# A change to a kernel

A Trainium2 kernel in Tile for eight cores. Each change is traced through the code before it is run; then its result is given, and at the end why.

## The inputs

From the reference program:

~~~python
D_MODEL = 1024
BATCH = 1
SEQ = 256
DEPTH = 1
MEM_LEN = 256
W_A = D_MODEL
A_CONV = 3
W_B = D_MODEL
B_CONV = 31
X_HEADS = 4
X_HEAD_DIM = D_MODEL // X_HEADS
W_X = X_HEADS * X_HEAD_DIM
N_BRANCH = 3
N_IN = 3 * W_A + 2 * W_B + W_X + N_BRANCH * D_MODEL
SPLITS = [W_A, 2 * W_A, 3 * W_A, 3 * W_A + 2 * W_B, 3 * W_A + 2 * W_B + W_X]
N_GROUPS = 4
EXPERTS_PER_GROUP = 8
N_EXPERTS = N_GROUPS * EXPERTS_PER_GROUP
TOP_K_IN_GROUP = 2
D_FF_EXPERT = D_MODEL // 2
EPS = 1e-6
kernel_name = "hybrid_gated_conv_xattn_hmoe"
_drawn_inputs = setup_float32
def setup_float32(seed: int = 0) -> dict:
    key = jax.random.key(0)
    ks = jax.random.split(key, 26)
    f32 = jnp.float32
    nrm = lambda k, shape, scale: jax.random.normal(k, shape, f32) * scale
    L, D = DEPTH, D_MODEL
    return {
        "x": nrm(ks[0], (BATCH, SEQ, D), 1.0),
        "mem": nrm(ks[1], (BATCH, MEM_LEN, D), 1.0),
        "mix_norm_g": 1.0 + nrm(ks[2], (L, D), 0.02),
        "mem_norm_g": 1.0 + nrm(ks[3], (L, D), 0.02),
        "w_in": nrm(ks[4], (L, D, N_IN), D ** -0.5),
        "b_gate": nrm(ks[5], (L, N_BRANCH * D), 0.02),
        "conv_a_w": nrm(ks[6], (L, A_CONV, W_A), A_CONV ** -0.5),
        "w_out_a": nrm(ks[7], (L, W_A, D), W_A ** -0.5),
        "b_glu": nrm(ks[8], (L, 2 * W_B), 0.02),
        "conv_b_w": nrm(ks[9], (L, B_CONV, W_B), B_CONV ** -0.5),
        "conv_b_b": nrm(ks[10], (L, W_B), 0.02),
        "ln_b_g": 1.0 + nrm(ks[11], (L, W_B), 0.02),
        "ln_b_b": nrm(ks[12], (L, W_B), 0.02),
        "w_out_b": nrm(ks[13], (L, W_B, D), W_B ** -0.5),
        "b_out_b": nrm(ks[14], (L, D), 0.02),
        "w_kv": nrm(ks[15], (L, D, 2 * W_X), D ** -0.5),
        "w_out_x": nrm(ks[16], (L, W_X, D), W_X ** -0.5),
        "w_o": nrm(ks[17], (L, D, D), D ** -0.5),
        "ffn_norm_g": 1.0 + nrm(ks[18], (L, D), 0.02),
        "w_group": nrm(ks[19], (L, D, N_GROUPS), D ** -0.5),
        "b_group": nrm(ks[20], (L, N_GROUPS), 0.01),
        "w_router": nrm(ks[21], (L, D, N_EXPERTS), D ** -0.5),
        "b_router": nrm(ks[22], (L, N_EXPERTS), 0.01),
        "w_gate_up": nrm(ks[23], (L, N_EXPERTS, D, 2 * D_FF_EXPERT), D ** -0.5),
        "w_down": nrm(ks[24], (L, N_EXPERTS, D_FF_EXPERT, D), D_FF_EXPERT ** -0.5),
        "final_norm_g": 1.0 + nrm(ks[25], (D,), 0.02),
    }
def setup_float32(seed=0):
    import zlib
    import numpy as np
    out = dict(_drawn_inputs(seed))
    spreads = {}
    factors = {'mem_norm_g': 8.0,
     'b_gate': 5.542,
     'b_glu': 2.888,
     'conv_b_b': 2.955,
     'ln_b_g': 28.153,
     'ln_b_b': 24.594,
     'b_out_b': 19.254,
     'b_group': 50.04,
     'b_router': 36.1,
     'final_norm_g': 7.851,
     'ffn_norm_g': 6.869}
    for name, (base, spread) in spreads.items():
        noise = np.random.default_rng([zlib.crc32(name.encode()), seed]).standard_normal(out[name].shape)
        drawn = base * np.exp(spread * noise) if base else spread * noise
        out[name] = jnp.asarray(drawn.astype(out[name].dtype))
    for name, factor in factors.items():
        out[name] = (out[name] * factor).astype(out[name].dtype)
    return out
def setup_inputs():
    return {k: jnp.asarray(v).astype(jnp.bfloat16) for k, v in setup_float32(0).items()}
~~~

## The kernel

This version passes the check below. Lines that stand in the diff are not repeated here, as marked.

~~~python
import concourse.bass as bass
from concourse import mybir
from concourse.masks import make_identity, make_upper_triangular
BF = mybir.dt.bfloat16
F16 = mybir.dt.float16
F32 = mybir.dt.float32
ALU = mybir.AluOpType
ACTF = mybir.ActivationFunctionType
AX = mybir.AxisListType
EPS = 1e-6
CAP = 64
BIG = 1e30
NT = 20
def input_shard_spec():
    eight = ("core_a", "core_b", "hbm")
    return {
        "w_gate_up": (None, eight, None, None),
        "w_down": (None, eight, None, None),
        "conv_b_w": (None, None, eight),
        "conv_a_w": (None, None, eight),
        "conv_b_b": (None, eight),
        "ln_b_g": (None, eight),
        "ln_b_b": (None, eight),
        "b_out_b": (None, eight),
        "w_out_a": (None, None, eight),
        "w_out_b": (None, None, eight),
        "w_out_x": (None, None, eight),
        "w_o": (None, None, eight),
        "w_group": (None, eight, None),
        "w_router": (None, eight, None),
    }
def kernel(tc, ins, outs):
    nc = tc.nc
    with (
        tc.sbuf_pool(name="moe", bufs=1) as mp,
        tc.sbuf_pool(name="keep", bufs=1) as kp,
# ... lines 37 to 43 stand in the diff
    out = outs[0]
    G = [list(range(8))]
    V, S, P, T, D = nc.vector, nc.scalar, nc.gpsimd, nc.tensor, nc.sync
    cur = []
    nbank = [0]
    def sb(shape, dt, name, tag=None, bufs=None):
        kw = {"bufs": bufs} if bufs else {}
# ... lines 51 to 57 stand in the diff
    cur.append(first.__enter__())
    raw = sb([128, 4, 1024], BF, "raw")
# ... lines 60 to 75 stand in the diff
    make_identity(nc, idb[:])
    P.dma_start(out=vsB[16:24], in_=rows128("mem_norm_g"))
# ... lines 78 to 84 stand in the diff
    warm = keep([128, 1], F32, "warm")
    S.activation(warm[:], zw[:, 0:1], ACTF.Tanh)
    pid = D.partition_id()
    pidt = T.partition_id()
# ... lines 89 to 109 stand in the diff
    w_av = wload("w_av", wi, c128, 128)
# ... lines 111 to 254 stand in the diff
    S.activation(thg[:], thg[:], ACTF.Tanh, bias=hb[:, 0:1], scale=0.5)
    V.tensor_tensor(vb[:], ps_v[:, 0:256], rB[:], ALU.mult)
    V.tensor_scalar(vb[:], vb[:], col(8), None, ALU.add)
    V.scalar_tensor_tensor(up[:, 30:286], thg[:], 1.0, vb[:], ALU.add, ALU.mult)
    u2 = sb([128, 2, 286], F16, "u2")
    S.copy(u2[:, 0], up[:])
# ... lines 261 to 294 stand in the diff
    st = sb([128, 4], F32, "st")
# ... lines 296 to 323 stand in the diff
    kk = sb([128, 2, 2, 256], F16, "kk")
# ... lines 325 to 336 stand in the diff
    lv = sb([128, 2], F32, "lv")
    V.tensor_tensor(lv[:], sr[:, 0:2], sr[:, 0:2], ALU.mult)
    V.tensor_tensor(lv[:], sr[:, 2:4], lv[:], ALU.subtract)
    V.tensor_scalar(lv[:], lv[:], 0.0, EPS, ALU.max, ALU.add)
    rsq(lv[:])
# ... lines 342 to 375 stand in the diff
    pr = sb([128, 2, 256], F16, "pr")
# ... lines 377 to 406 stand in the diff
        for m in range(2):
# ... lines 408 to 437 stand in the diff
    ps_yx = bank()
    XAv = XA[:].rearrange("p (d th) h (b t) -> p d b h th t", th=2, b=2)
    for h in range(2):
        for d in range(4):
            for b in range(2):
                T.matmul(ps_yx[:, 0:256], w_ox[:, 2 * d + b], XAv[:, d, b, h], start=(h == 0 and d == 0 and b == 0), stop=(h == 1 and d == 3 and b == 1))
    ps_ya = proj(w_oa, [A])
    mx_ = sb([128, 256], F32, "mx_", "k32")
    V.tensor_tensor(mx_[:], ps_yx[:, 0:256], sg[2][:], ALU.mult)
    V.tensor_tensor(mb[:], mb[:], mx_[:], ALU.add)
    ma = sb([128, 256], F32, "ma", "q32")
    V.tensor_tensor(ma[:], ps_ya[:, 0:256], sg[0][:], ALU.mult)
    V.tensor_tensor(ma[:], ma[:], mb[:], ALU.add)
# ... lines 451 to 478 stand in the diff
    ps_l = bank()
# ... lines 480 to 513 stand in the diff
    V.tensor_tensor(
        em[:].rearrange("p a (g e) -> p a g e", g=4),
        lg[:, :, 4:36].rearrange("p a (g e) -> p a g e", g=4),
        pen[:].unsqueeze(3).to_broadcast([128, 2, 4, 8]), ALU.add)
    top = sb([128, 2, 8], F32, "top")
    for a in range(2):
        V.max(top[:, a], em[:, a])
    mask = sb([128, 2, 32], F16, "mask")
    V.tensor_tensor(mask[:], em[:], top[:, :, 1:2].to_broadcast([128, 2, 32]), ALU.is_ge)
    ps_p = bank()
    T.matmul(ps_p[:, 0:32], ut[:], mask[:, 0], start=True, stop=True)
    T.matmul(ps_p[:, 32:64], ut[:], mask[:, 1], start=True, stop=False)
# ... lines 526 to 549 stand in the diff
    wsum = sb([128, 2], F32, "wsum")
    V.tensor_reduce(wsum[:], we[:], AX.X, ALU.add)
    V.tensor_tensor(wsum[:], wsum[:], gs[:], ALU.mult)
    V.reciprocal(wsum[:], wsum[:])
# ... lines 554 to 637 stand in the diff
~~~

## The check

Each version is built for the chip and then run in the instruction-level simulator with its race detector on. The run must end, and the outputs must be finite and agree with the reference within bounds. A version can fail by a data race, a semaphore race, a deadlock, NaN or inf, wrong values, a read of memory that it has not written, or a refusal by the build. The simulator fills memory that was never written with NaN and refuses most reads of bytes that still belong to an earlier tile. Tile gives a tile its slot at its first write; tiles of one tag take their slots in the order in which the code first writes them, while other ready work may be reordered; a deadlock over slots is found when the kernel is built.

## Change 1, to the kernel above

~~~diff
--- before.py
+++ after.py
@@ -37,7 +37,7 @@
         tc.psum_pool(name="ps", bufs=1) as pp,
     ):
         E = mybir.EngineType
-        with tc.manual_schedule(engines={E.PE, E.Activation, E.DVE}):
+        with tc.manual_schedule(engines={E.PE, E.Activation, E.DVE, E.Pool, E.SP}):
             body(tc, ins, outs, mp, kp, pp)
 def body(tc, ins, outs, mp, kp, pp):
     nc = tc.nc
@@ -51,7 +51,7 @@
         return cur[-1].tile(shape, dt, name=name, tag=tag or name, **kw)
     def keep(shape, dt, name):
         return kp.tile(shape, dt, name=name)
-    def bank(tag="mm", bufs=5, dt=F32):
+    def bank(tag="mm", bufs=6, dt=F32):
         nbank[0] += 1
         return pp.tile([128, 512 if dt == F32 else 1024], dt, name=f"b{nbank[0]}", tag=tag, bufs=bufs)
     first = tc.sbuf_pool(name="first", bufs=1)
@@ -60,16 +60,17 @@
     xt, mt = raw[:, 0:2], raw[:, 2:4]
     xs = ins["x"][0].rearrange("(a p) d -> p a d", p=128)
     ms = ins["mem"][0].rearrange("(a p) d -> p a d", p=128)
+    def rows128(nm):
+        return ins[nm][0].rearrange("(j p) -> j p", p=128)
     vsA = sb([8, 128], BF, "vsA")
     vsB = sb([55, 128], BF, "vsB")
     vsC = sb([39, 128], BF, "vsC")
     S.dma_start(out=xt[:, 0], in_=xs[:, 0])
-    S.dma_start(out=xt[:, 1], in_=xs[:, 1])
-    def rows128(nm):
-        return ins[nm][0].rearrange("(j p) -> j p", p=128)
-    D.dma_start(out=vsA[:], in_=rows128("mix_norm_g"))
+    D.dma_start(out=xt[:, 1], in_=xs[:, 1])
+    S.dma_start(out=vsA[:], in_=rows128("mix_norm_g"))
     D.dma_start(out=vsB[24:55], in_=ins["conv_b_w"][0])
-    D.dma_start(out=vsB[0:16], in_=rows128("b_glu"))
+    S.dma_start(out=vsB[0:16], in_=rows128("b_glu"))
+    D.dma_start(out=vsC[12:36], in_=rows128("b_gate"))
     neg = keep([128, 2], F32, "neg")
     P.memset(neg[:], -0.5)
     idb = keep([128, 128], BF, "idb")
@@ -78,7 +79,6 @@
     P.dma_start(out=vsC[0:8], in_=rows128("ffn_norm_g"))
     for i, nm in enumerate(("conv_b_b", "ln_b_g", "ln_b_b", "b_out_b")):
         P.dma_start(out=vsC[8 + i:9 + i], in_=ins[nm][:, :])
-    P.dma_start(out=vsC[12:36], in_=rows128("b_gate"))
     P.dma_start(out=vsC[36:39], in_=ins["conv_a_w"][0])
     zw = keep([128, 512], BF, "zw")
     V.memset(zw[:], 0.0)
@@ -89,21 +89,24 @@
     pidv = V.partition_id()
     wi = ins["w_in"][0].rearrange("(k p) n -> p k n", p=128)
     wkv = ins["w_kv"][0].rearrange("(k p) n -> p k n", p=128)
+    paced = []
+    def ld(o, i):
+        paced.append(D.dma_start(out=o, in_=i))
     def wload(name, src, off, n):
         t = sb([128, 8, n], BF, name)
-        D.dma_start(out=t[:], in_=src[:, :, bass.ds(off, n)])
+        ld(t[:], src[:, :, bass.ds(off, n)])
         return t
     def wload0(name):
         t = sb([128, 8, 128], BF, name)
-        D.dma_start(out=t[:], in_=ins[name][0].rearrange("(k p) n -> p k n", p=128))
+        ld(t[:], ins[name][0].rearrange("(k p) n -> p k n", p=128))
         return t
     c128 = pid * 128
     head = pid // 2
     w_gl = sb([128, 2, 8, 128], BF, "w_gl")
-    D.dma_start(out=w_gl[:, 0], in_=wi[:, :, bass.ds(c128 + 4096, 128)])
-    D.dma_start(out=w_gl[:, 1], in_=wi[:, :, bass.ds(c128 + 3072, 128)])
+    ld(w_gl[:, 0], wi[:, :, bass.ds(c128 + 4096, 128)])
+    ld(w_gl[:, 1], wi[:, :, bass.ds(c128 + 3072, 128)])
     w_gg, w_gv = w_gl[:, 0], w_gl[:, 1]
-    D.dma_start(out=mt, in_=ms)
+    ld(mt, ms)
     w_q = wload("w_q", wi, head * 256 + 5120, 256)
     w_k = wload("w_k", wkv, head * 256, 256)
     w_v = wload("w_v", wkv, head * 256 + 1024, 256)
@@ -111,144 +114,122 @@
     w_gc = wload("w_gc", wi, c128 + 2048, 128)
     w_gb = wload("w_gb", wi, c128 + 1024, 128)
     w_g = [wload(f"w_g{b}", wi, c128 + 6144 + 1024 * b, 128) for b in range(3)]
-    w_oa = wload0("w_out_a")
     w_ob = wload0("w_out_b")
     w_ox = wload0("w_out_x")
+    w_oa = wload0("w_out_a")
     w_o = wload0("w_o")
     xo = sb([128, 2, 128], BF, "xo")
     D.dma_start(out=xo[:], in_=xs[:, :, bass.ds(c128, 128)])
     wr = sb([128, 36], BF, "wr")
     D.dma_start(out=wr[:, 0:4], in_=ins["w_group"][0])
     D.dma_start(out=wr[:, 4:36], in_=ins["w_router"][0])
-    rows = keep([1, 1064], BF, "rows")
+    rows = keep([1, 296], BF, "rows")
     D.dma_start(out=rows[:, 0:4], in_=ins["b_group"][:, :])
     D.dma_start(out=rows[:, 4:36], in_=ins["b_router"][:, :])
-    D.dma_start(out=rows[:, 40:1064], in_=ins["final_norm_g"][:].unsqueeze(0))
-    gu, dn, moe_dmas = [], [], []
+    D.dma_start(out=rows[:, 40:168], in_=ins["final_norm_g"][:].unsqueeze(0)[:, bass.ds(c128, 128)])
+    D.dma_start(out=rows[:, 168:296], in_=ins["ffn_norm_g"][:, bass.ds(c128, 128)])
+    gu, dn = [], []
     for e in range(4):
         gu.append(mp.tile([128, 8, 1024], BF, name=f"gu{e}"))
         dn.append(mp.tile([128, 4, 1024], BF, name=f"dn{e}"))
-    def mload(dst, src, n):
-        for q in range(n):
-            moe_dmas.append(D.dma_start(out=dst[:, 2 * q:2 * q + 2], in_=src[:, 2 * q:2 * q + 2]))
-    for pr_ in range(2):
-        for e in (2 * pr_, 2 * pr_ + 1):
-            mload(gu[e], ins["w_gate_up"][0, e].rearrange("(k p) n -> p k n", p=128), 4)
-        for e in (2 * pr_, 2 * pr_ + 1):
-            mload(dn[e], ins["w_down"][0, e].rearrange("(k p) n -> p k n", p=128), 2)
+    for q in range(2):
+        for e in (2 * q, 2 * q + 1):
+            src = ins["w_gate_up"][0, e].rearrange("(k p) n -> p k n", p=128)
+            for i in range(4):
+                ld(gu[e][:, 2 * i:2 * i + 2], src[:, 2 * i:2 * i + 2])
+        for e in (2 * q, 2 * q + 1):
+            src = ins["w_down"][0, e].rearrange("(k p) n -> p k n", p=128)
+            for i in range(2):
+                ld(dn[e][:, 2 * i:2 * i + 2], src[:, 2 * i:2 * i + 2])
     dep = mybir.DependencyInfo(mybir.DependencyClass.Sync, mybir.DependencyReason.DATA)
-    for i in range(3, len(moe_dmas)):
-        tc.add_manual_dep(moe_dmas[i].ins, moe_dmas[i - 3].ins.name, dep, reason="pace")
+    for i in range(3, len(paced)):
+        tc.add_manual_dep(paced[i].ins, paced[i - 3].ins.name, dep, reason="pace")
     id32 = keep([128, 128], F32, "id32")
     make_identity(nc, id32[:])
     idf = keep([128, 128], F16, "idf")
     make_identity(nc, idf[:])
-    ones = keep([128, 128], F16, "ones")
-    P.memset(ones[:], 1.0)
-    onesb = keep([1, 128], BF, "onesb")
-    P.memset(onesb[:], 1.0)
-    up = sb([128, 286], F32, "up")
-    P.memset(up[:, 0:30], 0.0)
-    ga = sb([128, 258], F32, "ga")
-    P.memset(ga[:, 0:2], 0.0)
-    pay32 = keep([128, 2, 64], F32, "pay")
-    P.memset(pay32[:], 0.0)
-    fin32 = keep([128, 2, 68], F32, "fin")
-    P.memset(fin32[:], 0.0)
-    ut = keep([128, 128], F16, "ut")
-    make_upper_triangular(nc, ut[:], val=1.0, diag=False)
-    iot = keep([128, CAP], F32, "iot")
-    P.iota(iot[:], pattern=[[1, CAP]], base=1, channel_multiplier=0, allow_small_or_imprecise_dtypes=True)
     def rsq(t):
         P.tensor_tensor(t, t, neg[:], ALU.pow)
-    def gather(src, dst, pat="R p f -> S p R f"):
-        with tc.collective(replica_groups=G, shared_outs=[dst], sems=1) as cc:
-            (r,) = cc.sems
-            inc = cc.remote_dma_broadcast_einops(dst, src, remote_sem=r, repeat=pat)
-            cc.wait_inc(r, inc, acquire=[dst])
-    def gather2(srcs, dsts):
-        with tc.collective(replica_groups=G, shared_outs=[d[:] for d in dsts], sems=2) as cc:
-            rs_ = cc.sems
-            incs = [cc.remote_dma_broadcast_einops(d[:], s_, remote_sem=r, repeat="R p f -> S p R f") for s_, d, r in zip(srcs, dsts, rs_)]
-            for d, r, inc in zip(dsts, rs_, incs):
-                cc.wait_inc(r, inc, acquire=[d[:]])
-    wps = bank()
-    for i in range(5):
-        T.matmul(wps[:], zw[:, 0:128], zw[:], start=True, stop=True)
+    def collective(dsts):
+        cm = tc.collective(replica_groups=G, shared_outs=[d[:] for d in dsts], sems=len(dsts))
+        return cm, cm.__enter__()
+    def bcast(cc, i, src, dst, pat="R p f -> S p R f", **kw):
+        cc.wait_later = getattr(cc, "wait_later", [])
+        kw = kw or {"repeat": pat}
+        inc = cc.remote_dma_broadcast_einops(dst[:], src, remote_sem=cc.sems[i], **kw)
+        cc.wait_inc(cc.sems[i], inc, acquire=[dst[:]])
+    sta = sb([128, 8, 4], F32, "sta")
+    cm1, cc1 = collective([sta])
+    def burn(n, src=None):
+        ps = bank("tp", 2, BF)[:].bitcast(F32)
+        for i in range(n):
+            T.matmul(ps[:], zw[:, 0:128], zw[:], start=True, stop=True)
+    burn(5)
     ss = sb([128, 2], F32, "ss")
     junk = sb([128, 1024], BF, "junk")
     junk2 = sb([128, 1024], BF, "junk2", "mT")
     vt = keep([128, 68], F32, "vt")
+    vtr = keep([128, 40], F32, "vtr")
     vpa = bank()
     vpab = vpa[:].bitcast(BF)
     hb = keep([128, 32], F32, "hb")
+    dgs = sb([128, NT, 128], BF, "dgs")
     def col(i):
         return vt[:, i:i + 1]
+    def tr(ps, src, a):
+        for j in range(8):
+            T.transpose(ps[j % 2][:, (j // 2) * 256 + a * 128:(j // 2) * 256 + a * 128 + 128], src[:, a, j * 128:(j + 1) * 128], idb[:])
+    def split(ps, both, j, gc):
+        sl = ps[j % 2][:, (j // 2) * 256:(j // 2) * 256 + 256]
+        S.activation(both[:, 0, j], sl, ACTF.Copy, scale=col(gc + j))
+        V.scalar_tensor_tensor(both[:, 1, j], sl, col(gc + j), both[:, 0, j], ALU.mult, ALU.subtract)
+    def dg(eng, k):
+        if eng is S:
+            S.activation(dgs[:, k], idb[:], ACTF.Copy, scale=hb[:, 1 + k:2 + k])
+        else:
+            eng.tensor_scalar(dgs[:, k], idb[:], hb[:, 1 + k:2 + k], None, ALU.mult)
+    V.scalar_tensor_tensor(junk2[:], xt[:, 0], 1.0, xt[:, 0], ALU.mult, ALU.mult, accum_out=ss[:, 0:1])
+    S.activation(junk[:], xt[:, 1], ACTF.Square, accum_out=ss[:, 1:2])
+    xps = [bank("tp", 2, BF) for _ in range(2)]
     T.transpose(vpab[:, 0:8], vsA[:], idb[0:8, 0:8])
+    tr(xps, xt, 0)
+    tr(xps, xt, 1)
     T.transpose(vpab[:, 64:119], vsB[:], idb[0:55, 0:55])
     V.tensor_copy(vt[:, 0:8], vpab[:, 0:8])
-    V.scalar_tensor_tensor(junk2[:], xt[:, 0], 1.0, xt[:, 0], ALU.mult, ALU.mult, accum_out=ss[:, 0:1])
-    vtr = keep([128, 40], F32, "vtr")
+    rs = sb([128, 2], F32, "rs")
+    V.tensor_scalar(rs[:], ss[:], 1.0 / 1024, EPS, ALU.mult, ALU.add)
+    rsq(rs[:])
+    V.tensor_copy(vt[:, 10:41], vpab[:, 88:119])
     V.tensor_copy(vtr[:, 0:16], vpab[:, 64:80])
-    V.tensor_copy(vt[:, 41:49], vpab[:, 80:88])
-    V.tensor_copy(vt[:, 10:41], vpab[:, 88:119])
     V.tensor_copy(vt[:, 8:10], vtr[:, 0:16].rearrange("p (s c) -> p s c", c=8)[:, :, bass.ds(pidv, 1)].rearrange("p s c -> p (s c)"))
     V.tensor_scalar(hb[:], vt[:, 9:41], 0.5, None, ALU.mult)
-    dgs = sb([128, NT, 128], BF, "dgs")
-    for k in range(8):
-        V.tensor_scalar(dgs[:, k], idb[:], hb[:, 1 + k:2 + k], None, ALU.mult)
-    for k in range(NT - 4, NT):
-        P.tensor_scalar(dgs[:, k], idb[:], hb[:, 1 + k:2 + k], None, ALU.mult)
-    xps = [bank("tp", 2, BF) for _ in range(2)]
-    for a in range(2):
-        for j in range(8):
-            T.transpose(xps[j % 2][:, (j // 2) * 256 + a * 128:(j // 2) * 256 + a * 128 + 128], xt[:, a, j * 128:(j + 1) * 128], idb[:])
-    S.activation(junk[:], xt[:, 1], ACTF.Square, accum_out=ss[:, 1:2])
-    def split(ps, both, j, gc, eng):
-        sl = ps[j % 2][:, (j // 2) * 256:(j // 2) * 256 + 256]
-        S.activation(both[:, 0, j], sl, ACTF.Copy, scale=col(gc + j))
-        if eng is P:
-            t = cur[-1].tile([128, 256], F32, name="s32", tag="s32", bufs=2)
-            S.activation(t[:], sl, ACTF.Copy, scale=col(gc + j))
-            P.tensor_tensor(both[:, 1, j], t[:], both[:, 0, j], ALU.subtract)
-        else:
-            V.scalar_tensor_tensor(both[:, 1, j], sl, col(gc + j), both[:, 0, j], ALU.mult, ALU.subtract)
-    rs = sb([128, 2], F32, "rs")
+    V.tensor_copy(vt[:, 41:49], vpab[:, 80:88])
+    NP = NT // 2
+    for k in range(NT - NP, NT):
+        dg(P, k)
     xT = sb([128, 2, 8, 256], BF, "xT")
     ps_g, ps_v = bank(), bank()
-    def acc(ps, w, rhs, i, j, c0=0):
-        T.matmul(ps, w[:, j, c0:c0 + 128], rhs, start=(i == 0 and j == 0), stop=(i == 1 and j == 7))
     rB = sb([128, 256], F32, "rB")
     rp = bank()
     def spread(src, dst):
         for a in range(2):
             T.matmul(dst[:, a * 128:(a + 1) * 128], src[:, a:a + 1].to_broadcast([128, 128]), id32[:], start=True, stop=True)
     for j in range(8):
-        split(xps, xT, j, 0, V)
-        if j == 1:
-            V.tensor_scalar(rs[:], ss[:], 1.0 / 1024, EPS, ALU.mult, ALU.add)
-            rsq(rs[:])
+        split(xps, xT, j, 0)
         for i in range(2):
             for ps, w in ((ps_g, w_gg), (ps_v, w_gv)):
                 T.matmul(ps[:, 0:256], w[:, j, :], xT[:, i, j], start=(i == 0 and j == 0), stop=(i == 1 and j == 7))
         if j == 5:
             spread(rs, rp)
     S.copy(rB[:], rp[:, 0:256])
-    vpb = bank()
-    vpbb = vpb[:].bitcast(BF)
-    T.transpose(vpbb[:, 0:39], vsC[:], idb[0:39, 0:39])
-    V.tensor_copy(vt[:, 49:61], vpbb[:, 0:12])
-    V.tensor_copy(vt[:, 64:67], vpbb[:, 36:39])
-    V.tensor_copy(vtr[:, 0:24], vpbb[:, 12:36])
-    V.tensor_copy(vt[:, 61:64], vtr[:, 0:24].rearrange("p (s c) -> p s c", c=8)[:, :, bass.ds(pidv, 1)].rearrange("p s c -> p (s c)"))
-    V.tensor_copy(vt[:, 67:68], vt[:, 49:57][:, bass.ds(pidv, 1)])
-    for k in range(8, NT - 4):
-        V.tensor_scalar(dgs[:, k], idb[:], hb[:, 1 + k:2 + k], None, ALU.mult)
+    for k in range(NT - NP):
+        dg(S if k % 2 else V, k)
     mps = [bank("tp", 2, BF) for _ in range(2)]
-    for j in range(8):
-        for a in range(2):
-            T.transpose(mps[j % 2][:, (j // 2) * 256 + a * 128:(j // 2) * 256 + a * 128 + 128], mt[:, a, j * 128:(j + 1) * 128], idb[:])
+    tr(mps, mt, 0)
+    tr(mps, mt, 1)
     mT = sb([128, 2, 8, 256], BF, "mT")
+    up = sb([128, 286], F32, "up")
+    P.memset(up[:, 0:30], 0.0)
     thg = sb([128, 256], F32, "thg")
     vb = sb([128, 256], F32, "vb")
     V.tensor_tensor(thg[:], ps_g[:, 0:256], rB[:], ALU.mult)
@@ -261,34 +242,48 @@
     V.tensor_tensor(u2[:, 1], up[:], u2[:, 0], ALU.subtract)
     th = (pidt % 2) * 128
     thv = (pidv % 2) * 128
-    qps = [bank(), bank()]
-    def qproj(b, js):
-        for j in js:
+    ps_q = bank()
+    def qproj(b):
+        for j in range(8):
             for i in range(2):
-                T.matmul(qps[b][:, 0:128], w_q[:, j, b * 128:b * 128 + 128], xT[:, i, j, bass.ds(th, 128)], start=(i == 0 and j == 0), stop=(i == 1 and j == 7))
-    qproj(0, range(8))
-    qproj(1, range(4))
+                T.matmul(ps_q[:, b * 128:b * 128 + 128], w_q[:, j, b * 128:b * 128 + 128], xT[:, i, j, bass.ds(th, 128)], start=(i == 0 and j == 0), stop=(i == 1 and j == 7))
+    qproj(0)
+    qproj(1)
+    for j in range(8):
+        split(mps, mT, j, 41)
     ps_c = bank()
     for i in range(2):
         for k in range(NT):
             T.matmul(ps_c[:, 0:256], dgs[:, k], u2[:, i, k:k + 256], start=(i == 0 and k == 0), stop=(i == 1 and k == NT - 1))
+    vpb = bank()
+    vpbb = vpb[:].bitcast(BF)
+    T.transpose(vpbb[:, 0:39], vsC[:], idb[0:39, 0:39])
     cv = [sb([128, 256], F32, f"cv{i}") for i in range(2)]
-    V.tensor_scalar(cv[0][:], up[:, NT:NT + 256], hb[:, 1 + NT:2 + NT], col(57), ALU.mult, ALU.add)
-    V.tensor_scalar(cv[1][:], up[:, NT + 1:NT + 257], hb[:, 2 + NT:3 + NT], None, ALU.mult)
+    for i in range(2):
+        V.tensor_scalar(cv[i][:], up[:, NT + i:NT + i + 256], hb[:, 1 + NT + i:2 + NT + i], None, ALU.mult)
     for k in range(NT + 2, 31):
         c_ = cv[(k - NT) % 2]
         V.scalar_tensor_tensor(c_[:], up[:, k:k + 256], hb[:, 1 + k:2 + k], c_[:], ALU.mult, ALU.add)
-    V.tensor_tensor(cv[0][:], cv[0][:], cv[1][:], ALU.add)
-    V.tensor_tensor(cv[0][:], cv[0][:], ps_c[:, 0:256], ALU.add)
-    for j in range(8):
-        split(mps, mT, j, 41, V if j % 2 else P)
+    V.tensor_copy(vt[:, 49:61], vpbb[:, 0:12])
+    V.tensor_tensor(cv[1][:], cv[0][:], cv[1][:], ALU.add)
+    V.scalar_tensor_tensor(cv[0][:], ps_c[:, 0:256], col(57), cv[1][:], ALU.add, ALU.add)
     ssm = sb([128, 2], F32, "ssm")
     for a in range(2):
         S.activation(junk[:], mt[:, a], ACTF.Square, accum_out=ssm[:, a:a + 1])
     P.tensor_scalar(ssm[:], ssm[:], 1.0 / 1024, EPS, ALU.mult, ALU.add)
     rsq(ssm[:])
-    qproj(1, range(4, 8))
-    ps_ct = bank("ct", 1)
+    def proj(w, rhs, c0=0, ps=None, js=range(8)):
+        ps = ps or bank()
+        n = 8 * len(rhs)
+        for j in js:
+            for i, r in enumerate(rhs):
+                k = j * len(rhs) + i
+                T.matmul(ps[:, 0:256], w[:, j, c0:c0 + 128], r[:, j], start=(k == 0), stop=(k == n - 1))
+        return ps
+    mTs = [mT[:, 0], mT[:, 1]]
+    xTs = [xT[:, 0], xT[:, 1]]
+    k0 = proj(w_k, mTs, 0, js=range(4))
+    ps_ct = bank()
     for a in range(2):
         T.matmul(ps_ct[:, a * 128:(a + 1) * 128], cv[0][:, a * 128:(a + 1) * 128], id32[:], start=True, stop=True)
     ct = ps_ct[:, 0:256].rearrange("p (a c) -> p a c", a=2)
@@ -296,28 +291,18 @@
     V.tensor_reduce(st[:, 0:2], ct, AX.X, ALU.add)
     for a in range(2):
         S.activation(junk[:, 0:128], ct[:, a], ACTF.Square, accum_out=st[:, 2 + a:3 + a])
-    sta = sb([128, 8, 4], F32, "sta")
-    gather(st[:], sta[:])
-    def proj(w, rhs, c0=0):
-        ps = bank()
-        n = 8 * len(rhs)
-        for i, r in enumerate(rhs):
-            for j in range(8):
-                k = i * 8 + j
-                T.matmul(ps[:, 0:256], w[:, j, c0:c0 + 128], r[:, j], start=(k == 0), stop=(k == n - 1))
-        return ps
-    mTs = [mT[:, 0], mT[:, 1]]
-    xTs = [xT[:, 0], xT[:, 1]]
-    kps = [proj(w_k, mTs, 0)]
+    bcast(cc1, 0, st[:], sta)
+    cm1.__exit__(None, None, None)
+    proj(w_k, mTs, 0, k0, range(4, 8))
     rpm = bank()
     spread(ssm, rpm)
-    kps.append(proj(w_k, mTs, 128))
+    kps = [k0, proj(w_k, mTs, 128)]
     rBm = sb([128, 256], F32, "rBm")
     S.copy(rBm[:], rpm[:, 0:256])
     q32 = sb([128, 2, 128], F32, "q32")
     qq = sb([128, 2, 2, 128], F16, "qq")
     for b in range(2):
-        V.tensor_tensor(q32[:, b], qps[b][:, 0:128], rB[:, bass.ds(thv, 128)], ALU.mult)
+        V.tensor_tensor(q32[:, b], ps_q[:, b * 128:b * 128 + 128], rB[:, bass.ds(thv, 128)], ALU.mult)
     S.copy(qq[:, 0], q32[:])
     V.tensor_tensor(qq[:, 1], q32[:], qq[:, 0], ALU.subtract)
     k32 = sb([128, 2, 256], F32, "k32")
@@ -325,12 +310,20 @@
     for b in range(2):
         V.tensor_tensor(k32[:, b], kps[b][:, 0:256], rBm[:], ALU.mult)
         S.copy(kk[:, 0, b], k32[:, b])
+    for b in range(2):
         V.tensor_tensor(kk[:, 1, b], k32[:, b], kk[:, 0, b], ALU.subtract)
+    SG = [sb([128, 8, 256], F16, "SGh", "w_gl"), sb([128, 8, 256], F16, "SGl", "w_q")]
+    XA = sb([128, 8, 2, 256], F16, "XA", "raw")
+    XAf = XA[:].rearrange("p r h f -> p r (h f)")
+    A = sb([128, 8, 256], F16, "A", "w_k")
+    cm2, cc2 = collective([SG[0], SG[1], XAf, A])
+    V.tensor_copy(vt[:, 64:67], vpbb[:, 36:39])
+    V.tensor_copy(vtr[:, 0:24], vpbb[:, 12:36])
+    V.tensor_copy(vt[:, 61:64], vtr[:, 0:24].rearrange("p (s c) -> p s c", c=8)[:, :, bass.ds(pidv, 1)].rearrange("p s c -> p (s c)"))
+    V.tensor_copy(vt[:, 67:68], vt[:, 49:57][:, bass.ds(pidv, 1)])
     half = keep([128, 5], F32, "half")
-    P.tensor_scalar(half[:, 0:2], vt[:, 58:60], 0.5, None, ALU.mult)
-    P.tensor_scalar(half[:, 2:5], vt[:, 61:64], 0.5, None, ALU.mult)
-    gw = keep([128, 36], F32, "gw")
-    P.tensor_scalar(gw[:], wr[:], col(67), None, ALU.mult)
+    V.tensor_scalar(half[:, 0:2], vt[:, 58:60], 0.5, None, ALU.mult)
+    V.tensor_scalar(half[:, 2:5], vt[:, 61:64], 0.5, None, ALU.mult)
     sr = sb([128, 4], F32, "sr")
     V.tensor_reduce(sr[:], sta[:].rearrange("p r f -> p f r"), AX.X, ALU.add)
     V.tensor_scalar(sr[:], sr[:], 1.0 / 1024, None, ALU.mult)
@@ -342,34 +335,24 @@
     nu = sb([128, 2, 128], F32, "nu")
     for a in range(2):
         V.tensor_scalar(nu[:, a], ct[:, a], sr[:, a:a + 1], lv[:, a:a + 1], ALU.subtract, ALU.mult)
-    vps = []
-    for a in range(2):
+    ps_s = bank()
+    HL = ((0, 0), (0, 1), (1, 0))
+    n = 0
+    for h1, h2 in HL:
+        for b in range(2):
+            T.matmul(ps_s[:, 0:256], qq[:, h1, b], kk[:, h2, b], start=(n == 0), stop=(n == 5))
+            n += 1
+    def vproj(a):
         ps = bank()
         for i in range(2):
             for j in range(8):
                 T.matmul(ps[:, 0:256], mT[:, i, j, a * 128:(a + 1) * 128], w_v[:, j, :], start=(i == 0 and j == 0), stop=(i == 1 and j == 7))
-        vps.append(ps)
-        if a == 0:
-            ps_s = bank()
-            HL = ((0, 0), (0, 1), (1, 0))
-            n = 0
-            for b in range(2):
-                for h1, h2 in HL:
-                    T.matmul(ps_s[:, 0:256], qq[:, h1, b], kk[:, h2, b], start=(n == 0), stop=(n == 5))
-                    n += 1
+        return ps
+    vps = [vproj(0)]
     ps_n = bank()
     for a in range(2):
         T.matmul(ps_n[:, a * 128:(a + 1) * 128], nu[:, a], id32[:], start=True, stop=True)
-    lth = sb([128, 256], F32, "lth", "thg")
-    S.activation(lth[:], ps_n[:, 0:256], ACTF.Tanh, bias=half[:, 1:2], scale=half[:, 0:1])
-    ls = sb([128, 256], F32, "ls", "vb")
-    V.tensor_scalar(ls[:], ps_n[:, 0:256], half[:, 0:1], half[:, 1:2], ALU.mult, ALU.add)
-    V.scalar_tensor_tensor(ls[:], lth[:], 1.0, ls[:], ALU.add, ALU.mult)
-    sp = sb([128, 2, 256], F16, "sp")
-    S.copy(sp[:, 0], ls[:])
-    V.tensor_tensor(sp[:, 1], ls[:], sp[:, 0], ALU.subtract)
-    SG = [sb([128, 8, 256], F16, "SGh", "w_gl"), sb([128, 8, 256], F16, "SGl", "w_q")]
-    gather2([sp[:, 0], sp[:, 1]], SG)
+    vps.append(vproj(1))
     mx = sb([128, 1], F32, "mx")
     sm = sb([128, 1], F32, "sm")
     pe = sb([128, 256], F32, "pe")
@@ -377,30 +360,35 @@
     V.tensor_reduce(mx[:], ps_s[:, 0:256], AX.X, ALU.max)
     V.tensor_scalar(mx[:], mx[:], -0.0625, None, ALU.mult)
     S.activation(pe[:], ps_s[:, 0:256], ACTF.Exp, bias=mx[:], scale=0.0625, accum_out=sm[:])
+    lth = sb([128, 256], F32, "lth", "thg")
+    S.activation(lth[:], ps_n[:, 0:256], ACTF.Tanh, bias=half[:, 1:2], scale=half[:, 0:1])
+    ls = sb([128, 256], F32, "ls", "vb")
     V.reciprocal(sm[:], sm[:])
     V.tensor_scalar(pe[:], pe[:], sm[:], None, ALU.mult)
     S.copy(pr[:, 0], pe[:])
     V.tensor_tensor(pr[:, 1], pe[:], pr[:, 0], ALU.subtract)
+    V.tensor_scalar(ls[:], ps_n[:, 0:256], half[:, 0:1], half[:, 1:2], ALU.mult, ALU.add)
+    V.scalar_tensor_tensor(ls[:], lth[:], 1.0, ls[:], ALU.add, ALU.mult)
+    sp = sb([128, 2, 256], F16, "sp")
+    S.copy(sp[:, 0], ls[:])
+    V.tensor_tensor(sp[:, 1], ls[:], sp[:, 0], ALU.subtract)
+    bcast(cc2, 0, sp[:, 0], SG[0])
+    bcast(cc2, 1, sp[:, 1], SG[1])
     vv = sb([128, 2, 2, 256], F16, "vv")
     for a in range(2):
         S.activation(vv[:, a, 0], vps[a][:, 0:256], ACTF.Copy, scale=ssm[:, a:a + 1])
         V.scalar_tensor_tensor(vv[:, a, 1], vps[a][:, 0:256], ssm[:, a:a + 1], vv[:, a, 0], ALU.mult, ALU.subtract)
     ps_av = proj(w_av, xTs)
-    ps_gc = proj(w_gc, xTs)
     pst = bank("tp", 2, F16)
     for h in range(2):
         for m in range(2):
             c = (2 * h + m) * 128
             T.transpose(pst[:, c:c + 128], pr[:, h, m * 128:(m + 1) * 128], idf[:])
     pT = sb([128, 2, 2, 128], F16, "pT")
-    pTf = pT[:].rearrange("p h m t -> p (h m t)")
-    S.copy(pTf[:], pst[:, 0:512])
-    rB2 = sb([128, 256], F32, "rB2", "s32", 2)
-    P.tensor_tensor(rB2[:], rB[:], rB[:], ALU.mult)
-    av = sb([128, 256], F32, "av", "k32")
-    V.tensor_tensor(av[:], ps_av[:, 0:256], rB2[:], ALU.mult)
-    V.tensor_tensor(ga[:, 2:258], ps_gc[:, 0:256], av[:], ALU.mult)
-    ps_gb = proj(w_gb, xTs)
+    S.copy(pT[:].rearrange("p h m t -> p (h m t)"), pst[:, 0:512])
+    rB2 = sb([128, 256], F32, "rB2")
+    V.tensor_tensor(rB2[:], rB[:], rB[:], ALU.mult)
+    ps_gc = proj(w_gc, xTs)
     ps_x = bank()
     for b in range(2):
         n = 0
@@ -408,30 +396,39 @@
             for h1, h2 in HL:
                 T.matmul(ps_x[:, b * 128:(b + 1) * 128], vv[:, m, h1, b * 128:(b + 1) * 128], pT[:, h2, m], start=(n == 0), stop=(n == 5))
                 n += 1
+    av = sb([128, 256], F32, "av", "k32")
+    V.tensor_tensor(av[:], ps_av[:, 0:256], rB2[:], ALU.mult)
     xb = sb([128, 2, 256], F16, "xb")
     S.copy(xb[:, 0], ps_x[:, 0:256])
     V.tensor_tensor(xb[:, 1], ps_x[:, 0:256], xb[:, 0], ALU.subtract)
-    XA = sb([128, 8, 2, 256], F16, "XA", "raw")
-    gather(xb[:].rearrange("p h f -> p (h f)"), XA[:].rearrange("p r h f -> p r (h f)"))
+    bcast(cc2, 2, xb[:].rearrange("p h f -> p (h f)"), XAf)
+    ga = sb([128, 258], F32, "ga")
+    P.memset(ga[:, 0:2], 0.0)
+    V.tensor_tensor(ga[:, 2:258], ps_gc[:, 0:256], av[:], ALU.mult)
+    ps_gb = proj(w_gb, xTs)
     ca_ = sb([128, 256], F32, "ca_", "cv1")
     V.tensor_scalar(ca_[:], ga[:, 0:256], col(64), None, ALU.mult)
     for k in (1, 2):
         V.scalar_tensor_tensor(ca_[:], ga[:, k:k + 256], col(64 + k), ca_[:], ALU.mult, ALU.add)
-    gbr = sb([128, 256], F32, "gbr", "q32")
-    V.scalar_tensor_tensor(gbr[:], ps_gb[:, 0:256], 1.0 / 64, rB[:], ALU.mult, ALU.mult)
+    V.scalar_tensor_tensor(ca_[:], ca_[:], 1.0 / 64, rB[:], ALU.mult, ALU.mult)
     ab = sb([128, 256], F16, "ab")
-    V.tensor_tensor(ab[:], gbr[:], ca_[:], ALU.mult)
-    A = sb([128, 8, 256], F16, "A", "w_k")
-    gather(ab[:], A[:])
+    V.tensor_tensor(ab[:], ps_gb[:, 0:256], ca_[:], ALU.mult)
+    bcast(cc2, 3, ab[:], A)
+    cm2.__exit__(None, None, None)
     sg = []
-    for b in range(3):
+    for b in (1, 2, 0):
         ps = proj(w_g[b], xTs)
         t = sb([128, 256], F32, f"sg{b}")
         V.tensor_tensor(t[:], ps[:, 0:256], rB[:], ALU.mult)
         S.activation(t[:], t[:], ACTF.Tanh, bias=half[:, 2 + b:3 + b], scale=0.5)
         c = 32.0 if b == 0 else 0.5
-        P.tensor_scalar(t[:], t[:], c, c, ALU.mult, ALU.add)
+        S.activation(t[:], t[:], ACTF.Copy, scale=c, bias=c)
         sg.append(t)
+    sg = [sg[2], sg[0], sg[1]]
+    M = [sb([128, 8, 256], F16, "Mh", "mT"), sb([128, 8, 256], F16, "Ml", "w_v")]
+    Z1 = keep([128, 8, 74], F32, "Z1")
+    Z = keep([128, 8, 256], BF, "Z")
+    cm3, cc3 = collective([M[0], M[1], Z1, Z])
     ps_yb = proj(w_ob, SG)
     mb = sb([128, 256], F32, "mb", "cv1")
     V.scalar_tensor_tensor(mb[:], ps_yb[:, 0:256], col(60), sg[1][:], ALU.add, ALU.mult)
@@ -451,28 +448,35 @@
     mg = sb([128, 2, 256], F16, "mg", "rBm")
     S.copy(mg[:, 0], ma[:])
     V.tensor_tensor(mg[:, 1], ma[:], mg[:, 0], ALU.subtract)
-    M = [sb([128, 8, 256], F16, "Mh", "mT"), sb([128, 8, 256], F16, "Ml", "w_v")]
-    gather2([mg[:, 0], mg[:, 1]], M)
-    bias_ps = bank()
-    T.matmul(bias_ps[:, 0:36], onesb[:], rows[:, 0:36], start=True, stop=True)
-    rbias = keep([128, 36], F32, "rbias")
-    S.copy(rbias[:], bias_ps[:, 0:36])
-    fg = keep([128, 1024], F32, "fg")
-    for h in range(2):
-        fp = bank()
-        T.matmul(fp[:], onesb[:], rows[:, 40 + 512 * h:552 + 512 * h], start=True, stop=True)
-        S.copy(fg[:, 512 * h:512 * h + 512], fp[:])
+    bcast(cc3, 0, mg[:, 0], M[0])
+    bcast(cc3, 1, mg[:, 1], M[1])
+    onesb = keep([1, 128], BF, "onesb")
+    P.memset(onesb[:], 1.0)
+    ones = keep([128, 128], F16, "ones")
+    P.memset(ones[:], 1.0)
+    ut = keep([128, 128], F16, "ut")
+    make_upper_triangular(nc, ut[:], val=1.0, diag=False)
+    iot = keep([128, CAP], F32, "iot")
+    P.iota(iot[:], pattern=[[1, CAP]], base=1, channel_multiplier=0, allow_small_or_imprecise_dtypes=True)
+    rw_ps = bank()
+    T.matmul(rw_ps[:, 0:296], onesb[:], rows[:], start=True, stop=True)
+    rw = keep([128, 296], F32, "rw")
+    S.copy(rw[:], rw_ps[:, 0:296])
+    rbias, fg, ng = rw[:, 0:36], rw[:, 40:168], rw[:, 168:296]
+    gw = keep([128, 36], F32, "gw")
+    V.tensor_scalar(gw[:], wr[:], col(67), None, ALU.mult)
     ps_w = bank()
     for a in range(2):
         T.matmul(ps_w[:, a * 128:(a + 1) * 128], xo[:, a], idb[:], start=(a == 0), stop=False, skip_group_check=True)
+    ps_t = bank()
+    for a in range(2):
+        T.matmul(ps_t[:, a * 128:(a + 1) * 128], idb[:], xo[:, a], start=(a == 0), stop=False, skip_group_check=True)
+    burn(5)
     for h in range(2):
         for r in range(8):
             T.matmul(ps_w[:, 0:256], w_o[:, r], M[h][:, r], start=False, stop=(h == 1 and r == 7), skip_group_check=True)
     nT = sb([128, 256], F32, "nT", "nu")
     S.copy(nT[:], ps_w[:, 0:256])
-    ps_t = bank()
-    for a in range(2):
-        T.matmul(ps_t[:, a * 128:(a + 1) * 128], idb[:], xo[:, a], start=(a == 0), stop=False, skip_group_check=True)
     for a in range(2):
         for r in range(8):
             T.matmul(ps_t[:, a * 128:(a + 1) * 128], M[0][:, r, a * 128:(a + 1) * 128], w_o[:, r], start=False, stop=(a == 1 and r == 7), skip_group_check=True)
@@ -480,34 +484,35 @@
     for a in range(2):
         T.matmul(ps_l[:, a * 64:a * 64 + 36], nT[:, a * 128:(a + 1) * 128], gw[:], start=True, stop=True)
     jk = sb([128, 128], F32, "jk", "vb")
-    for a in range(2):
-        S.activation(jk[:], ps_t[:, a * 128:(a + 1) * 128], ACTF.Square, accum_out=pay32[:, a, 36:37])
-    V.tensor_copy(pay32[:, :, 0:36], ps_l[:, 0:128].rearrange("p (a f) -> p a f", a=2)[:, :, 0:36])
+    pay = keep([128, 2, 37], F32, "pay")
+    for a in range(2):
+        S.activation(jk[:], ps_t[:, a * 128:(a + 1) * 128], ACTF.Square, accum_out=pay[:, a, 36:37])
+    V.tensor_copy(pay[:, :, 0:36], ps_l[:, 0:128].rearrange("p (a f) -> p a f", a=2)[:, :, 0:36])
+    bcast(cc3, 2, pay[:].rearrange("p a f -> p (a f)"), Z1)
     xnew = keep([128, 2, 128], F32, "xnew")
     V.tensor_copy(xnew[:].rearrange("p a f -> p (a f)"), ps_t[:, 0:256])
-    zx = keep([128, 2, 128], F16, "zx")
-    V.tensor_copy(zx[:], xnew[:])
+    zx = keep([128, 2, 128], BF, "zx")
+    V.tensor_tensor(zx[:], xnew[:], ng.unsqueeze(1).to_broadcast([128, 2, 128]), ALU.mult)
+    bcast(cc3, 3, zx[:].rearrange("p a f -> p (a f)"), Z)
+    cm3.__exit__(None, None, None)
     first.__exit__(None, None, None)
     second = tc.sbuf_pool(name="second", bufs=1, reuse_waits="tile")
     cur.append(second.__enter__())
-    Z1 = sb([128, 8, 128], F32, "Z1")
-    gather(pay32[:].rearrange("p a f -> p (a f)"), Z1[:])
-    Z = sb([128, 8, 256], F16, "Z")
-    gather(zx[:].rearrange("p a f -> p (a f)"), Z[:])
     L = sb([128, 2, 37], F32, "L")
-    V.tensor_reduce(L[:], Z1[:].rearrange("p r (a f) -> p a f r", a=2)[:, :, 0:37, :], AX.X, ALU.add)
+    V.tensor_reduce(L[:], Z1[:].rearrange("p r (a f) -> p a f r", a=2), AX.X, ALU.add)
     rz = sb([128, 2], F32, "rz")
     V.tensor_scalar(rz[:], L[:, :, 36], 1.0 / 1024, EPS, ALU.mult, ALU.add)
     rsq(rz[:])
     lg = sb([128, 2, 36], F32, "lg")
     for a in range(2):
-        V.scalar_tensor_tensor(lg[:, a], L[:, a, 0:36], rz[:, a:a + 1], rbias[:], ALU.mult, ALU.add)
+        V.scalar_tensor_tensor(lg[:, a], L[:, a, 0:36], rz[:, a:a + 1], rbias, ALU.mult, ALU.add)
+    Zs = sb([128, 2, 8, 128], BF, "Zs")
+    for a in range(2):
+        S.activation(Zs[:, a], Z[:, :, a * 128:(a + 1) * 128], ACTF.Copy, scale=rz[:, a:a + 1])
     gm = sb([128, 2], F32, "gm")
     V.tensor_reduce(gm[:], lg[:, :, 0:4], AX.X, ALU.max)
     gd = sb([128, 2, 4], F32, "gd")
     V.tensor_tensor(gd[:], lg[:, :, 0:4], gm[:].unsqueeze(2).to_broadcast([128, 2, 4]), ALU.subtract)
-    ge = sb([128, 2, 4], F32, "ge")
-    S.activation(ge[:], gd[:], ACTF.Exp)
     pen = sb([128, 2, 4], F32, "pen")
     V.tensor_scalar(pen[:], gd[:], 0.0, -BIG, ALU.is_lt, ALU.mult)
     em = sb([128, 2, 32], F32, "em")
@@ -526,24 +531,24 @@
     T.matmul(ps_p[:, 32:64], ones[:], mask[:, 0], start=False, stop=True)
     wd = sb([128, 2, 32], F32, "wd")
     V.tensor_tensor(wd[:], em[:], top[:, :, 0:1].to_broadcast([128, 2, 32]), ALU.subtract)
-    we = sb([128, 2, 32], F32, "we")
-    S.activation(we[:], wd[:], ACTF.Exp)
     pown = sb([128, 2, 4], F32, "pown")
     po = pidv * 4
     V.scalar_tensor_tensor(pown[:], ps_p[:, 0:64].rearrange("p (a e) -> p a e", a=2)[:, :, bass.ds(po, 4)], 1.0, mask[:, :, bass.ds(po, 4)], ALU.add, ALU.mult)
-    sel = sb([128, 2, 4 * CAP], F16, "sel")
-    for e in range(4):
-        for a in range(2):
-            V.tensor_scalar(sel[:, a, e * CAP:(e + 1) * CAP], iot[:], pown[:, a, e:e + 1], rz[:, a:a + 1], ALU.is_equal, ALU.mult)
+    sel = sb([128, 2, 4, CAP], BF, "sel")
+    iotb = iot[:].unsqueeze(1).to_broadcast([128, 4, CAP])
+    for a in range(2):
+        V.tensor_tensor(sel[:, a], iotb, pown[:, a].unsqueeze(2).to_broadcast([128, 4, CAP]), ALU.is_equal)
+    ge = sb([128, 2, 4], F32, "ge")
+    S.activation(ge[:], gd[:], ACTF.Exp)
+    we = sb([128, 2, 32], F32, "we")
+    S.activation(we[:], wd[:], ACTF.Exp)
     zg = sb([128, 8, 4 * CAP], BF, "zg")
-    for r in range(8):
+    for r2 in range(4):
         ps = bank()
-        for a in range(2):
-            T.matmul(ps[:, 0:256], Z[:, r, a * 128:a * 128 + 128], sel[:, a], start=(a == 0), stop=(a == 1))
-        if r % 2:
-            V.tensor_scalar(zg[:, r], ps[:, 0:256], col(49 + r), None, ALU.mult)
-        else:
-            S.activation(zg[:, r], ps[:, 0:256], ACTF.Copy, scale=col(49 + r))
+        for r in range(2):
+            for a in range(2):
+                T.matmul(ps[:, r * 256:(r + 1) * 256], Zs[:, a, 2 * r2 + r], sel[:, a].rearrange("p e c -> p (e c)"), start=(a == 0), stop=(a == 1))
+        (V.tensor_copy if r2 % 2 else S.copy)(zg[:, 2 * r2:2 * r2 + 2].rearrange("p r c -> p (r c)"), ps[:])
     gs = sb([128, 2], F32, "gs")
     V.tensor_reduce(gs[:], ge[:], AX.X, ALU.add)
     V.tensor_tensor(we[:], we[:], mask[:], ALU.mult)
@@ -554,84 +559,94 @@
     V.tensor_scalar(wsum[:], wsum[:], 0.5, None, ALU.mult)
     comb = sb([128, 2, 4], F32, "comb")
     V.tensor_tensor(comb[:], we[:, :, bass.ds(po, 4)], wsum[:].unsqueeze(2).to_broadcast([128, 2, 4]), ALU.mult)
-    selw = sb([128, 2, 4 * CAP], F16, "selw")
-    for e in range(4):
-        for a in range(2):
-            V.tensor_scalar(selw[:, a, e * CAP:(e + 1) * CAP], iot[:], pown[:, a, e:e + 1], comb[:, a, e:e + 1], ALU.is_equal, ALU.mult)
-    swT = sb([128, 2, 256], F16, "swT")
-    gps = []
-    for q in range(2):
-        pg, pu = bank(), bank()
-        gps.append((pg, pu))
-        for n, ps in enumerate((pg, pu)):
-            for k in range(8):
-                for i in range(2):
-                    e = 2 * q + i
-                    T.matmul(ps[i * 64:(i + 1) * 64, :], zg[:, k, e * CAP:(e + 1) * CAP], gu[e][:, k, n * 512:(n + 1) * 512], start=(k == 0), stop=(k == 7))
-        if q == 0:
-            pw = bank("tp", 2, F16)
-            for a in range(2):
-                for s in range(2):
-                    T.transpose(pw[:, s * 256 + a * 128:s * 256 + a * 128 + 128], selw[:, a, s * 128:(s + 1) * 128], idf[:])
-            S.copy(swT[:].rearrange("p s t -> p (s t)"), pw[:, 0:512])
-    hTs = []
-    for q in range(2):
-        pg, pu = gps[q]
+    selw = sb([128, 2, 4, CAP], BF, "selw")
+    for a in range(2):
+        V.tensor_tensor(selw[:, a], sel[:, a], comb[:, a].unsqueeze(2).to_broadcast([128, 4, CAP]), ALU.mult)
+    Y = sb([128, 8, 256], BF, "Y")
+    F = sb([128, 8, 130 * 2], BF, "F")
+    F32v = F[:].bitcast(F32)
+    cm4, cc4 = collective([Y, F32v])
+    swT = sb([128, 2, 256], BF, "swT")
+    def gate_up(q, n):
+        ps = bank()
+        for k in range(8):
+            for i in range(2):
+                e = 2 * q + i
+                T.matmul(ps[i * 64:(i + 1) * 64, :], zg[:, k, e * CAP:(e + 1) * CAP], gu[e][:, k, n * 512:(n + 1) * 512], start=(k == 0), stop=(k == 7))
+        return ps
+    def act1(q, pg):
         tg = sb([128, 512], F32, f"tg{q}")
         S.activation(tg[:], pg[:], ACTF.Tanh, scale=0.5)
         V.scalar_tensor_tensor(tg[:], tg[:], 1.0, pg[:], ALU.add, ALU.mult)
+        return tg
+    def act2(q, tg, pu):
         h_ = sb([128, 512], BF, f"h{q}")
         V.tensor_tensor(h_[:], tg[:], pu[:], ALU.mult)
+        return h_
+    def hT_(q, h_):
         ph = bank("tp", 2, BF)
         for k in range(4):
             T.transpose(ph[:, k * 128:(k + 1) * 128], h_[:, k * 128:(k + 1) * 128], idb[:])
         hT = sb([128, 4, 128], BF, f"hT{q}")
         S.copy(hT[:].rearrange("p k s -> p (k s)"), ph[:, 0:512])
-        hTs.append(hT)
-    ysb = []
-    for q in range(2):
-        yb = sb([128, 1024], F16, f"yb{q}")
+        return hT
+    def down(q, hT):
+        yb = sb([128, 1024], BF, f"yb{q}")
         for n in range(2):
             ps = bank()
             for k in range(4):
                 for i in range(2):
-                    T.matmul(ps[i * 64:(i + 1) * 64, :], hTs[q][:, k, i * 64:(i + 1) * 64], dn[2 * q + i][:, k, n * 512:(n + 1) * 512], start=(k == 0), stop=(k == 3))
+                    T.matmul(ps[i * 64:(i + 1) * 64, :], hT[:, k, i * 64:(i + 1) * 64], dn[2 * q + i][:, k, n * 512:(n + 1) * 512], start=(k == 0), stop=(k == 3))
             (S.copy if n else V.tensor_copy)(yb[:, n * 512:(n + 1) * 512], ps[:])
-        ysb.append(yb)
+        return yb
+    pg0 = gate_up(0, 0)
+    tg0 = act1(0, pg0)
+    pu0 = gate_up(0, 1)
+    pw = bank("tp", 2, BF)
+    for a in range(2):
+        for s in range(2):
+            T.transpose(pw[:, s * 256 + a * 128:s * 256 + a * 128 + 128], selw[:, a].rearrange("p e c -> p (e c)")[:, s * 128:(s + 1) * 128], idb[:])
+    S.copy(swT[:].rearrange("p s t -> p (s t)"), pw[:, 0:512])
+    h0 = act2(0, tg0, pu0)
+    pg1 = gate_up(1, 0)
+    tg1 = act1(1, pg1)
+    pu1 = gate_up(1, 1)
+    hT0 = hT_(0, h0)
+    h1 = act2(1, tg1, pu1)
+    y0 = down(0, hT0)
+    hT1 = hT_(1, h1)
+    y1 = down(1, hT1)
+    ysb = [y0, y1]
     Pt = sb([128, 8, 2, 128], BF, "Pt")
+    pcs = {}
     for a in range(2):
         for n in range(2):
-            ps = bank()
+            pcs[a, n] = bank()
             for q in range(2):
-                T.matmul(ps[:], swT[:, q, a * 128:(a + 1) * 128], ysb[q][:, n * 512:(n + 1) * 512], start=(q == 0), stop=(q == 1))
-            (S.copy if n else V.tensor_copy)(Pt[:, 4 * n:4 * n + 4, a], ps[:].rearrange("p (r f) -> p r f", r=4))
-    Y = sb([128, 8, 256], BF, "Y")
-    with tc.collective(replica_groups=G, shared_outs=[Y[:]], sems=1) as cc:
-        (r_,) = cc.sems
-        inc = cc.remote_dma_broadcast_einops(Y[:], Pt[:].rearrange("p s a f -> p s (a f)"), remote_sem=r_, rearrange="R p S f -> S p R f")
-        cc.wait_inc(r_, inc, acquire=[Y[:]])
-    fin = fin32[:].bitcast(BF)
+                T.matmul(pcs[a, n][:], swT[:, q, a * 128:(a + 1) * 128], ysb[q][:, n * 512:(n + 1) * 512], start=(q == 0), stop=(q == 1))
+            (S.copy if n else V.tensor_copy)(Pt[:, 4 * n:4 * n + 4, a], pcs[a, n][:].rearrange("p (r f) -> p r f", r=4))
+    bcast(cc4, 0, Pt[:].rearrange("p s a f -> p s (a f)"), Y, rearrange="R p S f -> S p R f")
+    fin = keep([128, 130 * 2], BF, "fin")
+    fin32 = fin[:].bitcast(F32)
     xf = sb([128, 2, 128], F32, "xf")
     fj = sb([128, 128], F32, "fj")
     psf = bank()
     for r in range(8):
         T.matmul(psf[:, 0:256], idb[:], Y[:, r], start=(r == 0), stop=(r == 7))
     V.tensor_tensor(xf[:].rearrange("p a f -> p (a f)"), psf[:, 0:256], xnew[:].rearrange("p a f -> p (a f)"), ALU.add)
-    V.tensor_copy(fin[:, :, 0:128], xf[:])
-    for a in range(2):
-        S.activation(fj[:], xf[:, a], ACTF.Square, accum_out=fin32[:, a, 64:65])
-    F32t = sb([128, 8, 136], F32, "F")
-    F = F32t[:].bitcast(BF)
-    gather(fin32[:].rearrange("p a f -> p (a f)"), F32t[:])
+    V.tensor_tensor(fin[:, 0:256].rearrange("p (a f) -> p a f", a=2), xf[:], fg.unsqueeze(1).to_broadcast([128, 2, 128]), ALU.mult)
+    for a in range(2):
+        S.activation(fj[:], xf[:, a], ACTF.Square, accum_out=fin32[:, 128 + a:129 + a])
+    bcast(cc4, 1, fin32, F32v)
+    cm4.__exit__(None, None, None)
     fs = sb([128, 2], F32, "fs")
-    V.tensor_reduce(fs[:], F32t[:].rearrange("p r (a f) -> p a f r", a=2)[:, :, 64, :], AX.X, ALU.add)
+    V.tensor_reduce(fs[:], F32v[:, :, 128:130].rearrange("p r a -> p a r"), AX.X, ALU.add)
     V.tensor_scalar(fs[:], fs[:], 1.0 / 1024, EPS, ALU.mult, ALU.add)
     rsq(fs[:])
     ov = out[0].rearrange("(a p) d -> p a d", p=128)
-    ob = sb([128, 2, 1024], BF, "ob")
-    for a in range(2):
-        V.scalar_tensor_tensor(
-            ob[:, a].rearrange("p (r f) -> p r f", r=8), F[:, :, a * 136:a * 136 + 128], fs[:, a:a + 1],
-            fg[:].rearrange("p (r f) -> p r f", r=8), ALU.mult, ALU.mult)
-        D.dma_start(out=ov[:, a], in_=ob[:, a])
+    ob = [sb([128, 8, 128], BF, f"ob{a}") for a in range(2)]
+    S.activation(ob[0][:], F[:, :, 0:128], ACTF.Copy, scale=fs[:, 0:1])
+    V.tensor_scalar(ob[1][:], F[:, :, 128:256], fs[:, 1:2], None, ALU.mult)
+    D.dma_start(out=ov[:, 1], in_=ob[1][:].rearrange("p r f -> p (r f)"))
+    S.dma_start(out=ov[:, 0], in_=ob[0][:].rearrange("p r f -> p (r f)"))
     second.__exit__(None, None, None)
~~~

### Trace

1. The hunks, in order.
- `manual_schedule` gains Pool and SP. Tag "mm" goes from 5 banks to 6, and tag "ct" disappears.
- The first loads move among queues. `ld` collects DMAs into `paced`, which covers the weights and experts.
- `rows` shrinks from `[1, 1064]` to `[1, 296]`, with slices of two norm gains.
- Memsets and constants move or vanish. `gather` and `gather2` become `collective` with `bcast`, entered early as `cm1` to `cm4`.
- `split` loses its Pool form. Diagonals are built by P, S and V. `qps` becomes one bank, `ps_q`.
- The PE order around k, v and scores changes, as does the order of `sg`.
- `bias_ps` and `fp` become one matmul into `rw_ps`.
- `pay`, `zx`, `Z1` and `Z` change shape, dtype or pool. `sel` and `selw` become bf16, and `zg` packs two r per bank.
- The expert phase is unrolled, `fin` and `F` are repacked, and the output is split over two queues.

2. Does PSUM still fit? "mm" takes 6 and "tp" takes 2, which makes 8. The old sum was 5 + 2 + 1 = 8. The Trainium skill's PSUM page gives eight 2 KiB banks per partition. It fits.

3. Can the "mm" ring block now that PE, V and S are in order? Numbered as if in strict rotation (the free slot that a tile takes may be another):
- vpa 1, ps_g 2, ps_v 3, rp 4, ps_q 5, ps_c 6, vpb 1. `vpa`'s copies into `vt` stand far earlier on V.
- In rotation k0 takes 2 (released by `thg`), ps_ct 3 (by `vb`), rpm 4 (by `S.copy(rB...)`).
- In rotation the second k projection takes 5, held by `ps_q` until the `q32` products. Those need `ps_q` and `rB` only; V reaches them after the `st` reduce, whose `ps_ct` matmuls precede the second projection on PE. No cycle.
- In rotation ps_s takes 6, and vps[0] takes 1, which needs `vpbb[:, 36:39]` and `[12:36]` read; both stand on V before the `sr` work.
- In rotation ps_n takes 2, vps[1] 3 (released by `nu`), ps_av 4, ps_gc 5, ps_x 6, ps_gb 1.
- In rotation the gates take 2, 3, 4; yb, yx, ya 5, 6, 1; rw 2, ps_w 3, ps_t 4, ps_l 5, ps_p 6; the zg banks 1 to 4.
- In rotation gate/up take 5, 6, 1, 2; down 3, 4, 5, 6; `pcs` 1 to 4; psf 5. Apart from the second k projection, each earlier reader is traced before the new writer.

4. "tp": `burn(5)` takes one slot with no reader, then `xps` takes two, and `mps` follows the `xT` splits. Later come pst, burn, pw, ph, ph. The `bitcast(F32)` of 1024 bf16 is 512 fp32, one bank. Nothing waits backwards.

5. Do early collective entries expose live buffers to remote writes? `cm2` enters after `kk`, with tags w_gl, w_q, raw and w_k. The last readers are the `ps_g`/`ps_v` matmuls, `qproj`, the `ssm` squares of `mt` and the second k projection, all written above the entry. `cm3` takes mT and w_v after `vproj(1)`. Destinations are therefore declared after the old tiles' accesses. How `wait_inc` is placed on engines is not printed; each `bcast` sends before it waits, in one order on all cores, so peers do not wait in a circle by these lines. Each send has its own `cc.sems[i]`.

6. Pacing: DMA i waits for DMA i−3, which is earlier on the same SP queue. DMA 3 waits for 0; the last waits for one three back. `xo`, `wr` and `rows` stand between and wait for no later DMA. Closed.

7. Accumulation: `qproj(0)` completes before `qproj(1)` starts in the same bank, so the second's start clears bits of a finished group and not its data. The k0 group is split around `ps_ct`, which is another bank; j 0 to 3 starts, j 7 stops. In the `zg` banks r=0 finishes before r=1 starts. Sound by the PSUM page's rule that `first_mm` clears bits, not data.

8. Indices: the gate list is built as (1, 2, 0), and `[sg[2], sg[0], sg[1]]` restores 0, 1, 2. `ng` multiplies each core's own 128 channels into `zx`, replacing `col(49 + r)` on `zg`; `gw` still uses col(67). The numbers agree.

9. Are the tiles whose memsets vanished fully written? `pay` is `[128, 2, 37]`: columns 0:36 from V, 36 from `accum_out`, so 37 of 37. `fin` has 260 bf16: 0:256 from V, and fp32 words 128 and 129 cover bf16 256:260. Complete. `hb` reads vt 9:41, which the copies into 8:10 and 10:41 cover.

10. The same question for `rows = keep([1, 296], BF, "rows")`. Its writes are `rows[:, 0:4]`, `rows[:, 4:36]`, `rows[:, 40:168]` and `rows[:, 168:296]`. The lengths add to 4 + 32 + 128 + 128 = 292. Columns 36, 37, 38 and 39 have no writer, and the diff contains no memset of `rows`.
The old tile had the same gap, but its readers were `rows[:, 0:36]` and `rows[:, 40 + 512 * h:552 + 512 * h]`, which stepped around it.
The new reader is `T.matmul(rw_ps[:, 0:296], onesb[:], rows[:], start=True, stop=True)`. It takes all 296 columns, the four unwritten ones included.

11. Is that read harmless? Arithmetically each moving column gives its own output column, so NaN would stay in `rw_ps[:, 36:40]`, and `S.copy(rw[:], rw_ps[:, 0:296])` carries it to `rw[:, 36:40]`. `rbias` ends at 36 and `fg` begins at 40, so no output is touched. But the check lists a read of unwritten memory as a way to fail in itself, and these eight bytes are read on every core and every schedule.

12. Remaining operands: `Zs`, `sel`, `selw`, `swT` and `yb` are all bf16, matching in each matmul and with `idb` in the transposes. Pool's remaining operands are in SBUF. No further fault appears.

13. Weighing: the order and slot questions close, and so do the collectives as far as the lines show. The certain fault is the `rw_ps` matmul's read of `rows[:, 36:40]`. The forecast is a failure by a read of never-written memory; the same bytes reported as NaN on the way is the nearest alternative.

Verdict before the run: it reads memory that it has not written, or goes out of bounds (chance of passing: 14 in 100).

### Result

The version read memory that it had not written, or went out of bounds.

~~~text
concourse.bass_interp.WorkerFailure: Worker process crashed during simulation: 1 (exit code 1), 2 (exit code 1), 3 (exit code 1), 4 (exit code 1), 8 (exit code 1)
Worker 1 raised RuntimeError: Attempt to read data for sbuf tensor rows_177 (id: 30) accessed memory that's partially uninitialized
(The other workers' errors are in this exception's `raised`, and on stderr.)
~~~

## Trying a fix

Step 10 found this fault: worker 1's "partially uninitialized" read of `rows_177` is the 296-column `rw_ps` matmul meeting `rows[:, 36:40]`. A repair can write those four columns; a memset there keeps the single matmul and every slice of `rw` unchanged.

~~~diff
--- before.py
+++ after.py
@@ -125,4 +125,5 @@
     D.dma_start(out=wr[:, 4:36], in_=ins["w_router"][0])
     rows = keep([1, 296], BF, "rows")
+    P.memset(rows[:, 36:40], 0.0)
     D.dma_start(out=rows[:, 0:4], in_=ins["b_group"][:, :])
     D.dma_start(out=rows[:, 4:36], in_=ins["b_router"][:, :])
~~~

The memset and the four loads now write 4 + 292 = 296 columns, disjoint from each other, so the matmul reads only written bytes. Pool gains one instruction that waits for nothing, and no space is added. The remaining risk is a second fault after the matmul: a race in `cm3` or `cm4`, or values moved by the bf16 `zx`, `Zs` and `selw`. The earlier traces of fills and slots make a pass likelier. Chance of passing: 82 in 100.

The patched version passed the check.

The run confirms that writing `rows[:, 36:40]` is enough for this check; the patched version was not run on a chip. The patch cures the fault: every column that the `rw_ps` matmul reads now has a writer. It costs one small Pool memset. "Waits for nothing" holds for data only, since Pool, now in `manual_schedule`, keeps its order. Packing `rows` to 292 columns, with its slices shifted, would also close the gap.

## Why change 1 failed

The deciding rule comes from the check's text: a version can fail by a read of memory that it has not written, whatever becomes of the value. Before the change, separate matmuls over slices stepped round the gap.

Only the checker objects. With a contraction of one row, each column of `rows` yields only its own output column, and `rbias`, `fg` and `ng` take none from the gap. The code therefore shows no harm to the result on a chip (not run).

The trace in hindsight. The forecast was right, by the true cause: step 10 decides, and it holds.

A recount of the "mm" `bank()` calls gives the rotation numbers that step 3 names, which need not be the slots taken: vpa, ps_g, ps_v, rp, ps_q and ps_c have 1 to 6, vpb has 1 again, the second k projection has 5 and ps_s has 6.

Step 5 left the engine of `wait_inc` open. By default it executes nothing and holds no engine; this core's later accesses to the acquired buffer wait. The patched version's passing run showed no fault from the ring, the pacing or the early entries in the simulator.

To carry over. When several slice reads of a padded tile are merged into one full-width read, add up the written columns against the tile's width; a gap the old slices stepped round becomes a read of unwritten bytes.
